# A change to a kernel

A Trainium2 kernel in Tile. Each change is traced through the code before it is run; then its result is given, and at the end why.

## The inputs

From the reference program:

~~~python
D_MODEL = 1024
BATCH = 1
SEQ = 1024
DEPTH = 1
RET_HEADS = 4
RET_QK_DIM = 128
RET_V_DIM = 256
RET_CHUNK = 128
RET_QK_W = RET_HEADS * RET_QK_DIM
RET_V_W = RET_HEADS * RET_V_DIM
NA_HEADS = 8
NA_HEAD_DIM = 64
NA_W = NA_HEADS * NA_HEAD_DIM
GRID_W = 64
NA_WIN_ROWS = 8
NA_WIN_COLS = 16
NA_Q_BLOCK_COLS = 16
NA_K_BLOCK_COLS = 32
NA_REL_ROWS = 2 * NA_WIN_ROWS - 1
NA_REL_COLS = 2 * NA_WIN_COLS - 1
D_FF = 2816
RMS_EPS = 1e-6
ROPE_BASE = 10000.0
NEG_INF = -1e30
MIX_SPLITS = (RET_QK_W, RET_QK_W, RET_V_W, RET_V_W, NA_W, NA_W, NA_W, D_MODEL, D_MODEL)
MIX_IN_W = sum(MIX_SPLITS)
kernel_name = "hybrid_retention_natten_macaron_block"
_drawn_inputs = setup_inputs
def setup_inputs(seed: int = 0) -> dict:
    key = jax.random.key(seed)
    ks = jax.random.split(key, 20)
    f32 = jnp.float32
    def w(k, shape, fan_in):
        return jax.random.normal(k, (DEPTH,) + shape, f32) * (fan_in ** -0.5)
    def gain(k):
        return 1.0 + 0.05 * jax.random.normal(k, (DEPTH, D_MODEL), f32)
    gamma0 = 1.0 - 2.0 ** (-5.0 - np.arange(RET_HEADS, dtype=np.float32))
    logit0 = jnp.asarray(np.log(gamma0 / (1.0 - gamma0)), f32)
    return {
        "x": jax.random.normal(ks[0], (BATCH, SEQ, D_MODEL), f32),
        "ffn1_pre_norm": gain(ks[1]),
        "ffn1_w_in": w(ks[2], (D_MODEL, 2 * D_FF), D_MODEL),
        "ffn1_w_out": w(ks[3], (D_FF, D_MODEL), D_FF),
        "ffn1_post_norm": gain(ks[4]),
        "mix_pre_norm": gain(ks[5]),
        "w_mix_in": w(ks[6], (D_MODEL, MIX_IN_W), D_MODEL),
        "ret_decay_fwd": logit0[None] + 0.1 * jax.random.normal(ks[7], (DEPTH, RET_HEADS), f32),
        "ret_decay_bwd": logit0[None] + 0.1 * jax.random.normal(ks[8], (DEPTH, RET_HEADS), f32),
        "na_rel_bias": 0.02 * jax.random.normal(ks[9], (DEPTH, NA_HEADS, NA_REL_ROWS, NA_REL_COLS), f32),
        "w_ret_out": w(ks[10], (RET_V_W, D_MODEL), RET_V_W),
        "w_na_out": w(ks[11], (NA_W, D_MODEL), NA_W),
        "w_mix_out": w(ks[12], (D_MODEL, D_MODEL), D_MODEL),
        "mix_post_norm": gain(ks[13]),
        "ffn2_pre_norm": gain(ks[14]),
        "ffn2_w_in": w(ks[15], (D_MODEL, 2 * D_FF), D_MODEL),
        "ffn2_w_out": w(ks[16], (D_FF, D_MODEL), D_FF),
        "ffn2_post_norm": gain(ks[17]),
    }
def setup_inputs(seed=0):
    import zlib
    import numpy as np
    out = dict(_drawn_inputs(seed))
    spreads = {}
    factors = {'na_rel_bias': 8.0, 'ffn2_post_norm': 3.635}
    for name, (base, spread) in spreads.items():
        noise = np.random.default_rng([zlib.crc32(name.encode()), seed]).standard_normal(out[name].shape)
        drawn = base * np.exp(spread * noise) if base else spread * noise
        out[name] = __import__('jax').numpy.asarray(drawn.astype(out[name].dtype))
    for name, factor in factors.items():
        out[name] = (out[name] * factor).astype(out[name].dtype)
    return out
~~~

## The kernel

This version passes the check below. Parts that the changes do not touch are left out, as marked.

~~~python
from contextlib import ExitStack
import numpy as np
import concourse.bass as bass
import concourse.tile as tile
from concourse import mybir
from concourse.masks import make_identity
from concourse._compat import with_exitstack
F32 = mybir.dt.float32
F32R = mybir.dt.float32r
AF = mybir.ActivationFunctionType
ALU = mybir.AluOpType
AX = mybir.AxisListType
PSUM = bass.MemoryType.PSUM
DRAM = bass.MemoryType.DRAM
P = 128
D = 1024
S = 1024
KT = D // P
TT = S // P
DFF = 2816
FT = DFF // P
EPS = 1e-6
RH = 4
NHP = 4
NA_FILL = (12, 2, 2)
RET_FILL = (14, 2, 2, 4, 2, 3, 0, 1, 2)
FLIP_FILL = (8, 8, 8, 8, 2)
LOADS = (0, 2, 4, 6, 9, 12, 14, 17, 20, 23, 26, 29)
NA_UNITS = ((0, 0, 0), (3, 1, 0), (1, 0, 1), (1, 0, 2), (4, 1, 1), (4, 1, 2), (2, 0, 3), (5, 1, 3))
KEY_OFF = (0, 8, 24, 32)
RET_SCALE = 128 ** -0.5
class Core:
    def __init__(self, tc, const, wpool, psum, dram):
        self.tc, self.nc = tc, tc.nc
        self.const, self.wpool, self.psum, self.dram = const, wpool, psum, dram
        nc = self.nc
        self.ident = const.tile([P, P], F32, name="ident")
        make_identity(nc, self.ident)
        self.mhalf = const.tile([P, 8], F32, name="mhalf")
        nc.gpsimd.memset(self.mhalf, -0.5)
        self.small = None
    def split(self, h, l, src, scale=None, eng=None):
        nc = self.nc
        hf = h.bitcast(F32)
        if scale is None:
            nc.scalar.copy(h, src)
            (eng or nc.vector).tensor_tensor(l, src, hf, ALU.subtract)
        else:
            nc.scalar.activation(h, src, AF.Copy, scale=scale)
            nc.vector.scalar_tensor_tensor(l, src, scale, hf, op0=ALU.mult, op1=ALU.subtract)
    def store(self, dst, src):
        self.nc.gpsimd.dma_start(dst, src)
    def raw(self, src, n=D):
        raw = self.wpool.tile([P, D], F32, tag="wraw", name="wraw", bufs=3)
        self.nc.sync.dma_start(raw[:, :n], src)
        return raw
    def piece(self, src, eng=None):
        h = self.wpool.tile([P, 512], F32R, tag="wh", name="wh", bufs=8)
        l = self.wpool.tile([P, 512], F32R, tag="wl", name="wl", bufs=8)
        self.split(h, l, src, eng=eng)
        return h, l
    def load_w(self, src):
        raw = self.raw(src)
        return [self.piece(raw[:, b * 512:(b + 1) * 512]) for b in range(2)]
    def mm3(self, ps, a, b, start, stop):
        mm = self.nc.tensor.matmul
        mm(ps, a[0], b[0], start=start, stop=False)
        mm(ps, a[0], b[1], start=False, stop=False)
        mm(ps, a[1], b[0], start=False, stop=stop)
    def bank(self, tag="ps", bufs=6):
        return self.psum.tile([P, 512], F32, tag=tag, name=tag, bufs=bufs)
    def rstd(self, ms, n):
        r = self.small.tile([P, 8], F32, tag="rstd", name="rstd", bufs=4)
        self.nc.gpsimd.tensor_tensor(r[:, :n], ms, self.mhalf[:, :n], ALU.pow)
        return r
    def norm_T(self, x, gain, t, pool, put, ss=None):
        nc = self.nc
        xn = pool.tile([P, D], F32, tag="tmp", name="tmp", bufs=3)
        if ss is None:
            ss = self.small.tile([P, 3], F32, tag="ss3", name="ss3", bufs=6)
            for b in range(2):
                bs = slice(b * 512, (b + 1) * 512)
                nc.scalar.activation(xn[:, bs], x[:, bs], AF.Square, scale=1.0 / 32.0, accum_out=ss[:, b:b + 1])
        with self.tc.high_priority(offset=100):
            nc.vector.tensor_scalar(ss[:, 2:3], ss[:, 0:1], ss[:, 1:2], EPS, ALU.add, ALU.add)
            r = self.rstd(ss[:, 2:3], 1)
        for b in range(2):
            bs = slice(b * 512, (b + 1) * 512)
            nc.vector.scalar_tensor_tensor(xn[:, bs], x[:, bs], r[:, 0:1], gain[:, bs], op0=ALU.mult, op1=ALU.mult)
        return lambda: self.flip([xn[:, :512], xn[:, 512:]], t, put)
    def flip(self, halves, t, put, tag="pt", bufs=2):
        for g, h in enumerate(halves):
            pt = self.bank(tag, bufs)
            for j in range(4):
                self.nc.tensor.transpose(pt[:, j * P:(j + 1) * P], h[:, j * P:(j + 1) * P], self.ident)
            f = put(t, g, pt.rearrange("p (k t) -> p k t", k=4))
        return f
    def proj_T(self, w, xop, nk, bank, h):
        for k in range(nk):
            ks = slice((k % 4) * P, (k % 4 + 1) * P)
            self.mm3(bank, [p[:, ks] for p in w[k // 4]], xop(k, h), k == 0, k == nk - 1)
    def out_proj(self, nk, lhs, wload, done, groups=((0, 1, 2), (3, 4, 5), (6, 7)), tail=3, lag=8, space=3):
        left = []
        def one(t, k, a, w):
            for e in [e for e in left if e[0] <= 0]:
                left.remove(e)
                f = e[1]()
                if f is not None:
                    left.append([2, f])
            for b in range(2):
                self.mm3(banks[t][b], a[t], w[b], k == 0, k == nk - 1)
            for e in left:
                e[0] -= 1
# ... lines 114 to 128 left out
class Filler:
    def __init__(self, gen):
        self.gen, self.marks = gen, set()
    def step(self):
        m = next(self.gen, "end")
        if m == "end":
            return False
        if m is not None:
            self.marks.add(m)
        return True
    def __call__(self, n):
        for _ in range(n):
            if not self.step():
                return
    def until(self, mark):
        while mark not in self.marks:
            assert self.step()
    def drain(self):
        while self.step():
            pass
class Ep:
    def __init__(self, c, pool, post, pre, half, resid, dst, put):
        self.c, self.pool, self.half, self.resid, self.dst, self.put = c, pool, half, resid, dst, put
        nc = c.nc
        self.post = pool.tile([P, D], F32, tag="gpost", name="gpost", bufs=1)
        nc.sync.dma_start(self.post, post)
        self.pre = None
        if pre is not None:
            self.pre = pool.tile([P, D], F32, tag="gpre", name="gpre", bufs=1)
            nc.sync.dma_start(self.pre, pre)
    def __call__(self, t, banks):
        c, nc = self.c, self.c.nc
        y = self.pool.tile([P, D], F32, tag="tmp", name="tmp", bufs=3)
        x = self.pool.tile([P, D], F32, tag="epx", name="epx", bufs=2)
        nc.sync.dma_start(x, self.resid(t))
        ss = c.small.tile([P, 3], F32, tag="ss3", name="ss3", bufs=6)
# ... lines 165 to 170 left out
        sx = c.small.tile([P, 3], F32, tag="ss3", name="ss3", bufs=6)
# ... lines 172 to 181 left out
class Winograd:
    NAMES = ("a11", "a12", "a22", "s1", "s2", "s3", "s4")
    def __init__(self, c, pools, tmp, bufs, spill=None):
        self.c, self.tmp, self.spill, self.s3_on_pool = c, tmp, spill, ()
        self.pools, self.bufs, self.ops = dict(zip(self.NAMES, (pools[i] for i in (0, 0, 1, 2, 2, 2, 2)))), bufs, {}
    def op(self, n):
        if n not in self.ops:
            self.ops[n] = [self.pools[n].tile([P, 4, 512], F32R, tag="x", name=f"{n}{q}",
                                              bufs=self.bufs[self.NAMES.index(n)]) for q in "hl"]
        return self.ops[n]
    def part(self, n, ts):
        return [q[:, :, ts] for q in self.op(n)]
    def put(self, t, g, pt):
# ... lines 195 to 199 left out
        def tmp():
            return self.tmp.tile([P, 4, P], F32, tag="cmb", name="cmb", bufs=4)
# ... lines 202 to 212 left out
        a21, s3 = self.a21, self.s3
        s1 = a21 if self.spill is None else tmp()
        c.split(*self.part("a22", ts), pt)
        nc.vector.tensor_tensor(s1, pt, a21, ALU.add)
        c.split(*self.part("s3", ts), s3)
        nc.vector.tensor_tensor(s3, pt, s3, ALU.subtract)
        c.split(*self.part("s1", ts), s1)
        c.split(*self.part("s2", ts), s3)
        nc.gpsimd.tensor_tensor(s3, h2, s3, ALU.subtract)
        nc.gpsimd.tensor_tensor(s3, s3, l2, ALU.add)
        return lambda: c.split(*self.part("s4", ts), s3, eng=nc.gpsimd)
def xslice(xop):
    def f(k, h):
        s = slice(h * 512, (h + 1) * 512)
        return xop[0][k // 4][:, k % 4, s], xop[1][k // 4][:, k % 4, s]
    return f
class Pairs:
    def __init__(self, c, x, srcs, held, saved=0):
        self.c, self.x, self.srcs, self.held, self.saved = c, x, srcs, held, saved
        self.begun = {}
        self.last = None
    def product(self, a, b, eng=None):
        bank = self.c.bank()
        ah, al = self.x.op(a)
        b = self.c.piece(b, eng)
        for k in range(4):
            self.c.mm3(bank, [p[:, k * P:(k + 1) * P] for p in b], (ah[:, k], al[:, k]), k == 0, k == 3)
        return bank
    def leads(self):
        for i in range(self.held):
            g = self.c.raw(self.srcs[i][0])
            self.begun[i] = []
            for j, a in enumerate(("a11", "a12")):
                self.begun[i].append(self.c.bank())
                b = self.c.piece(g[:, j * 512:(j + 1) * 512])
                ah, al = self.x.op(a)
                for k in range(4):
                    self.c.mm3(self.begun[i][j], [p[:, k * P:(k + 1) * P] for p in b], (ah[:, k], al[:, k]),
                               k == 0, k == 3)
                    yield
    def lead(self, save=None, between=(), on_pool=()):
        n = self.held + self.saved
        for i in (*range(self.held, n), *range(self.held)):
            if i in self.begun:
                continue
            g = self.c.raw(self.srcs[i][0])
            eng = self.c.nc.gpsimd if i in on_pool else None
            ps = [self.product("a11", g[:, :512], eng), self.product("a12", g[:, 512:], eng)]
            if between:
                f = between.pop(0)()
                if f is not None:
                    between.append(f)
            if i >= self.held:
                sb = [save(), save()]
                for a, b in zip(sb, ps):
                    for p, s in self.pieces(a):
                        self.c.nc.scalar.copy(p, b[:, s])
                ps = sb
            self.begun[i] = ps
    @staticmethod
    def pieces(a):
        a = a if isinstance(a, list) else [a]
        n = 512 // len(a)
        return [(p, slice(j * n, (j + 1) * n)) for j, p in enumerate(a)]
    def behind(self, e):
        if self.last is not None:
            self.c.tc.add_manual_dep(e.ins, self.last.name, mybir.DependencyInfo(
                mybir.DependencyClass.NoSync, mybir.DependencyReason.DATA), reason="order")
    def run(self, i, out, done):
        c, nc = self.c, self.c.nc
        tt = nc.vector.tensor_tensor
        g, u = (c.raw(a) for a in self.srcs[i])
        b11, b21, b12, b22 = g[:, :512], g[:, 512:], u[:, :512], u[:, 512:]
        t1, t3, t4 = b11, b12, b21
        t2 = c.wpool.tile([P, 512], F32, tag="t2", name="t2", bufs=1)
        p1 = self.begun[i][0] if i in self.begun else self.product("a11", b11)
        c11 = out(0)
        for p, s in self.pieces(p1):
            nc.scalar.copy(c11[:, s], p)
        self.behind(tt(t1, b12, b11, ALU.subtract))
        tt(t2, b22, t1, ALU.subtract)
        p6 = self.product("s2", t2)
        c12 = out(2)
        tt(c12, p6, c11, ALU.add)
        p2 = self.begun[i][1] if i in self.begun else self.product("a12", b21)
        for p, s in self.pieces(p2):
            tt(c11[:, s], p, c11[:, s], ALU.add)
        done(0)
        self.behind(tt(t3, b22, b12, ALU.subtract))
        p7 = self.product("s3", t3)
        c21 = out(1)
        self.last = tt(c21, p7, c12, ALU.add).ins
        p5 = self.product("s1", t1)
        c22 = out(3)
        tt(c22, p5, c21, ALU.add)
        tt(c12, p5, c12, ALU.add)
        done(3)
        tt(t4, b21, t2, ALU.subtract)
        p4 = self.product("a22", t4)
        tt(c21, p4, c21, ALU.add)
        done(1)
        p3 = self.product("s4", b22)
        tt(c12, p3, c12, ALU.add)
        done(2)
def ffn_in(c, pairs, pool, put):
    nc = c.nc
    for i in range(FT):
        gate = [pool.tile([P, 512], F32, tag=f"c{j}", name=f"c{j}", bufs=2) for j in range(2)]
        gt = pool.tile([P, S], F32, tag="gt", name="gt", bufs=3)
        up = gt[:, :512], gt[:, 512:]
        def done(j):
            if j < 2:
                nc.scalar.activation(gate[j], gate[j], AF.Silu)
            if j in (1, 2):
                nc.vector.tensor_tensor(up[j % 2], gate[j % 2], up[j % 2], ALU.mult)
        pairs.run(i, (*gate, *up).__getitem__, done)
        put(i, gt)
class LeftFactors:
    order = [j + h * FT // 2 for j in range(FT // 2) for h in range(2)]
    def __init__(self, c, tmp, dst):
        self.c, self.tmp, self.dst = c, tmp, dst
    def __call__(self, i, gt):
        c, eng, j = self.c, self.c.nc.gpsimd, i // 2
# ... lines 336 to 338 left out
        a11, a21, a12, a22 = self.a11, self.a21, gt[:, 512:], gt[:, :512]
        s = [self.tmp.tile([P, 4, P], F32, tag="cmb", name="cmb", bufs=4).rearrange("p k t -> p (k t)")
# ... lines 341 to 346 left out
class Blocks:
    def __init__(self, c, pools, raws):
        self.c, self.pools, self.raws, self.n = c, pools, raws, 0
    def __call__(self, src):
        p = self.pools[self.n % len(self.pools)]
        self.n += 1
        r = p.tile([P, 512], F32, tag="graw", name="graw", bufs=self.raws[p is not self.pools[0]])
        self.c.nc.sync.dma_start(r, src)
        a = [p.tile([P, 512], F32R, tag=g, name=g, bufs=self.pools.count(p)) for g in ("gh", "gl")]
        self.c.split(*a, r)
        return a
class Epilogue:
    def __init__(self, c, pool, post, pre, resid, dst, put):
        self.c, self.resid, self.dst, self.put = c, resid, dst, put
        self.src = post, pre
        self.post, self.pre = (None if g is None else pool.tile([P, D], F32, name=f"gain{i}")
                               for i, g in enumerate(self.src))
        ss = [c.small.tile([P, 6], F32, tag="ss4", name="ss4", bufs=TT) for _ in range(TT)]
        self.ss = [(s[:, :3], s[:, 3:]) for s in ss]
    def gains(self):
        for g, src in zip((self.post, self.pre), self.src):
            if g is not None:
                self.c.nc.sync.dma_start(g, src)
    def square(self, t, b, h, junk, out=None, eng=None):
        c = self.c
        c.nc.scalar.activation(junk, h, AF.Square, scale=1.0 / 16.0, accum_out=self.ss[t][0][:, b:b + 1])
        (eng or c.nc.gpsimd).tensor_tensor(h if out is None else out, h, self.post[:, b * 512:(b + 1) * 512], ALU.mult)
    def steps(self, t, x, halves):
        c, nc = self.c, self.c.nc
        ss, sx = self.ss[t]
# ... lines 377 to 394 left out
def ffn_out(c, tiles, q, blocks, w_out, gl, ep, side={}):
    nc = c.nc
    NK = FT // 2
    tt, add = nc.vector.tensor_tensor, nc.gpsimd.tensor_tensor
    spare = [t[2][:, 3] for b in tiles for t in b]
    later, rest, flips, xs = [], [], [], {}
    def quad(k, i, j):
        return tiles[i][j][k // 4][:, k % 4]
    def load(i, j, n):
        m = min(4, NK - 4 * n)
        nc.sync.dma_start(tiles[i][j][n][:, :m], w_out[2 * i + j][:, n * 2048:n * 2048 + m * 512]
                          .rearrange("p (k f) -> p k f", k=m))
    def xload(t):
        if t < 4 or ep.pre is None:
            tile = (tiles[0][1] + tiles[0][0])[t // 2]
            xs[t] = tile[:, t % 2 * 2:t % 2 * 2 + 2].rearrange("p k f -> p (k f)")
            nc.sync.dma_start(xs[t], ep.resid(t))
        else:
            xs[t] = c.raw(ep.resid(t))
    order = []
    def sub(out, a, b):
        e = nc.gpsimd.tensor_tensor(out, a, b, ALU.subtract).ins
        if order:
            c.tc.add_manual_dep(e, order[-1].name, mybir.DependencyInfo(
                mybir.DependencyClass.NoSync, mybir.DependencyReason.DATA), reason="order")
        order.append(e)
    def t1(k):
        sub(quad(k, 0, 0), quad(k, 0, 1), quad(k, 0, 0))
    def t2(k):
        sub(spare[k % 4], quad(k, 1, 1), quad(k, 0, 0))
    def t3(k):
        sub(quad(k, 0, 1), quad(k, 1, 1), quad(k, 0, 1))
    def t4(k):
        t2(k)
        sub(quad(k, 0, 0), quad(k, 1, 0), spare[k % 4])
    def p1(u, b):
        nc.scalar.copy(q[0][:, u], b)
    def p6(u, b):
        tt(q[1][:, u], b, q[0][:, u], ALU.add)
    def p5(u, b):
        nc.scalar.copy(q[2][:, u], b)
    def p7(u, b):
        tt(q[3][:, u], b, q[1][:, u], ALU.add)
        def more():
            xload(u)
            add(q[1][:, u], q[1][:, u], q[2][:, u], ALU.add)
            add(q[2][:, u], q[3][:, u], q[2][:, u], ALU.add)
            ep.square(u, 1, q[2][:, u], spare[u])
        later.extend((more, None))
    def p4(u, b):
        tt(q[3][:, u], b, q[3][:, u], ALU.add)
        ep.square(u, 0, q[3][:, u], b)
        later.extend(stages(u, (q[3][:, u], q[2][:, u])))
    def stages(t, halves):
        g = ep.steps(t, xs[t], halves)
        f = []
        return [lambda: next(g), lambda: next(g)] + [
            lambda: f.append(next(g)), lambda: f[0](*(("ps", 6) if i < 6 else ("pt", 2)))] * (ep.pre is not None)
    def p2(u, b):
        tt(q[0][:, u], b, q[0][:, u], ALU.add)
        ep.square(4 + u, 0, q[0][:, u], b)
# ... lines 456 to 471 left out
    def b11(k):
        if k < 4:
            if k % 2 == 0:
                raws.append(c.raw(w_out[0][:, k * 512:(k + 2) * 512]))
            return raws[-1][:, k % 2 * 512:k % 2 * 512 + 512]
        return quad(k, 0, 0)
# ... lines 478 to 487 left out
    def prepare(n):
        for f, n0 in zip((t1, t2, t3, t4), (8, 19, 24, 30)):
            if 0 <= n - n0 < NK:
                f(n - n0)
    def operand(n):
        if n < len(steps) and n not in operands:
            i, k = steps[n]
            operands[n] = blocks(gl[products[i][0]][:, k * 512:(k + 1) * 512]), c.piece(products[i][1](k))
    def one(u, k, a, b):
        c.mm3(banks[u], [p[:, u * P:(u + 1) * P] for p in a], b, k == 0, k == NK - 1)
# ... lines 498 to 529 left out
def stream(c, pool, src):
    def lhs(k, toks):
        n = len(toks) * P
        p0 = toks[0] * P
        raw = pool.tile([P, 384], F32, tag="graw", name="graw", bufs=2)
        h = pool.tile([P, 384], F32R, tag="gh", name="gh", bufs=3)
        l = pool.tile([P, 384], F32R, tag="gl", name="gl", bufs=3)
        c.nc.sync.dma_start(raw[:, :n], src(k)[:, p0:p0 + n])
        c.split(h[:, :n], l[:, :n], raw[:, :n])
        return {t: (h[:, j * P:(j + 1) * P], l[:, j * P:(j + 1) * P]) for j, t in enumerate(toks)}
    return lhs
def na_cores(c, pool, d, bias, fill, n0, n1, n2, side={}):
    nc = c.nc
    kop, qraw, qop, vop, ots, bts = {}, {}, {}, {}, {}, {}
    def qload(hp):
        qraw[hp] = [pool.tile([P, S], F32, tag="qraw", name="qraw", bufs=2) for _ in range(2)]
        for e in range(2):
            for half in range(2):
                nc.sync.dma_start(qraw[hp][e][64 * half:64 * half + 64], d["nq"][hp][64 * e:64 * e + 64])
    def qsplit(hp, cb):
        qop[hp, cb] = []
        for e in range(2):
            q = [pool.tile([P, 16, 16], F32R, tag=f"q{e}{p}", name=f"q{p}", bufs=2) for p in "hl"]
            c.split(*q, qraw[hp][e].rearrange("p (r c) -> p r c", c=64)[:, :, 16 * cb:16 * cb + 16], scale=0.125)
            qop[hp, cb].append([p.rearrange("p r c -> p (r c)") for p in q])
    def load(hp):
        kr = pool.tile([P, S], F32, tag="kraw", name="kraw", bufs=1)
        nc.sync.dma_start(kr, d["nk"][hp])
        kop[hp] = [pool.tile([P, S], F32R, tag=f"k{e}", name=f"k{e}", bufs=2) for e in range(2)]
        for e in range(2):
            es, es_ = slice(64 * e, 64 * e + 64), slice(64 - 64 * e, 128 - 64 * e)
            for b in range(2):
                bs = slice(b * 512, b * 512 + 512)
                c.split(kop[hp][e][es, bs], kop[hp][e][es_, bs], kr[es, bs], eng=nc.gpsimd if hp and b else None)
    def vload(hp, cb):
        vr = pool.tile([P, 4, P], F32, tag="vraw", name="vraw", bufs=1)
        vh = pool.tile([P, 4, P], F32R, tag="vh", name="vh", bufs=2)
        vl = pool.tile([P, 4, P], F32R, tag="vl", name="vl", bufs=2)
        nc.sync.dma_start(vr, d["nvg"][cb][:, :, hp * P:(hp + 1) * P].rearrange("t p d -> p t d"))
        c.split(vh, vl, vr)
        vop[hp, cb] = vh, vl
    def scores(hp, var, rg, cb):
        if (hp, var) not in bts:
            bts[hp, var] = pool.tile([P, 2, 384], F32, tag="bt", name="bt", bufs=2)
            nc.sync.dma_start(bts[hp, var], bias[hp, var])
        bt = bts[hp, var]
        s = pool.tile([P, 2, 384], F32, tag="s", name="s", bufs=2)
        st = c.small.tile([P, 6], F32, tag="nast", name="nast", bufs=4)
# ... lines 578 to 589 left out
        rc = c.small.tile([P, 2], F32, tag="ss", name="ss", bufs=4)
# ... lines 591 to 594 left out
    def flip(s):
        pth = pool.tile([P, 6, P], F32R, tag="pth", name="pth", bufs=2)
        ptl = pool.tile([P, 6, P], F32R, tag="ptl", name="ptl", bufs=2)
        for g in range(2):
            pt = c.bank("pt", 2)
            for j in range(3):
                i = 3 * g + j
                nc.tensor.transpose(pt[:, j * P:(j + 1) * P], s[:, i % 2, (i // 2) * P:(i // 2 + 1) * P], c.ident)
            c.split(pth[:, 3 * g:3 * g + 3], ptl[:, 3 * g:3 * g + 3],
                    pt[:, :384].rearrange("p (k t) -> p k t", k=3))
        return pth, ptl
    def values(hp, rg, cb, pt):
        if hp not in ots:
            ots[hp] = pool.tile([P, 16, 64], F32, tag="ot", name="ot", bufs=2)
# ... lines 609 to 620 left out
    s, pt = {}, {}
# ... lines 622 to 651 left out
class Decays:
    def __init__(self, c, pool, logits, tabs):
        nc = c.nc
        t = pool.tile([P, 8, 6], F32, name="dect")
        x = pool.tile([P, 8], F32, name="decx")
        nc.sync.dma_start(x, logits)
        a, e, z, w, s, lg = (t[:, :, i] for i in range(6))
        nc.vector.tensor_scalar(a, x, -1.0, None, ALU.mult)
        nc.vector.tensor_tensor(a, a, x, ALU.min)
        nc.scalar.activation(e, a, AF.Exp)
        nc.vector.tensor_scalar(w, e, 2.0, None, ALU.add)
        nc.vector.reciprocal(w, w)
        nc.vector.tensor_tensor(z, e, w, ALU.mult)
        nc.vector.tensor_tensor(w, z, z, ALU.mult)
        nc.vector.memset(s, 1.0 / 17.0)
        for n in (15, 13, 11, 9, 7, 5, 3, 1):
            nc.vector.tensor_tensor(s, s, w, ALU.mult)
            nc.vector.tensor_scalar(s, s, 1.0 / n, None, ALU.add)
        nc.vector.tensor_tensor(s, s, z, ALU.mult)
        nc.vector.tensor_scalar(lg, x, 0.0, None, ALU.min)
        nc.vector.scalar_tensor_tensor(lg, s, -2.0, lg, op0=ALU.mult, op1=ALU.add)
        self.lg = lg
        tb = pool.tile([P, 4], F32, name="dectb")
        nc.sync.dma_start(tb, tabs[:, 256:260])
        df = pool.tile([P, 2, P], F32, name="decd")
        nc.sync.dma_start(df.rearrange("p a b -> p (a b)"), tabs[:, :256])
        self.qd = pool.tile([P, 2, RH], F32, name="decq")
        self.kd = pool.tile([P, 2, RH], F32, name="deck")
        self.gc = pool.tile([P, 2, RH], F32, name="decg")
        self.dm = pool.tile([P, RH, P], F32, name="decm")
        for b in range(2):
            ls = lg[:, 4 * b:4 * b + 4]
            nc.vector.tensor_scalar(self.qd[:, b], ls, tb[:, b:b + 1], None, ALU.mult)
            nc.vector.tensor_scalar(self.kd[:, b], ls, tb[:, 2 + b:3 + b], None, ALU.mult)
            nc.vector.tensor_scalar(self.gc[:, b], ls, 128.0, None, ALU.mult)
        for h in range(RH):
            nc.vector.tensor_scalar(self.dm[:, h], df[:, 0], lg[:, h:h + 1], None, ALU.mult)
            nc.vector.scalar_tensor_tensor(self.dm[:, h], df[:, 1], lg[:, 4 + h:5 + h], self.dm[:, h],
                                           op0=ALU.mult, op1=ALU.add)
        for q in (self.qd, self.kd, self.gc, self.dm):
            nc.scalar.activation(q, q, AF.Exp)
        for q in (self.kd, self.dm):
            nc.vector.tensor_scalar(q, q, RET_SCALE, None, ALU.mult)
def rotate(eng, t, x, cos, sin):
    eng.tensor_tensor(t[0:64], x[64:128], sin[64:128], ALU.mult)
    eng.tensor_tensor(t[64:128], x[0:64], sin[0:64], ALU.mult)
    eng.tensor_tensor(x, x, cos, ALU.mult)
    eng.tensor_tensor(x, x, t, ALU.add)
def ret_cores(c, pool, spool, d, dec, fill, n):
    nc = c.nc
    NC = TT
    def load(h):
        raw = {}
        for q in "kq":
            raw[q] = pool.tile([P, S], F32, tag=f"{q}raw", name=f"{q}raw", bufs=1)
            nc.sync.dma_start(raw[q], d[f"r{q}"][h])
        return raw
    def split_qk(raw):
        ops = {q: [pool.tile([P, S], F32R, tag=f"{q}{p}", name=f"{q}{p}", bufs=1) for p in "hl"] for q in "kq"}
        for b in range(2):
            bs = slice(b * 512, (b + 1) * 512)
            for q in "kq":
                c.split(*[o[:, bs] for o in ops[q]], raw[q][:, bs])
        return ops
    def vchunks(h):
        vraw = {}
        def get(cc):
            if cc not in vraw:
                c0 = cc // 2 * 2
                vr = pool.tile([P, 2, 256], F32, tag="vraw", name="vraw", bufs=3)
                nc.sync.dma_start(vr, d["rv"][c0:c0 + 2, :, h * 256:(h + 1) * 256].rearrange("c p d -> p c d"))
                vraw[c0], vraw[c0 + 1] = vr[:, 0], vr[:, 1]
            v = [pool.tile([P, 256], F32R, tag=f"v{q}", name=f"v{q}", bufs=3) for q in "hl"]
            c.split(*v, vraw.pop(cc))
            return v
        return get
    def kdec(h, b, k):
        kd = [pool.tile([P, NC, P], F32R, tag=f"kd{q}", name=f"kd{q}", bufs=1) for q in "hl"]
        def half(g):
            pt = c.bank("pt", 2)
            for j in range(4):
                nc.tensor.transpose(pt[:, j * P:(j + 1) * P], k[:, (4 * g + j) * P:(4 * g + j + 1) * P], c.ident)
            c.split(*[q[:, 4 * g:4 * g + 4] for q in kd], pt.rearrange("p (k t) -> p k t", k=4),
                    scale=dec.kd[:, b, h:h + 1])
        return kd, half
    def update(h, b, kd, cc, v, old, new):
        up = c.bank()[:, :256]
        c.mm3(up, [q[:, cc] for q in kd], v, True, True)
        if old is None:
            nc.scalar.copy(new, up)
        else:
            nc.vector.scalar_tensor_tensor(new, old, dec.gc[:, b, h:h + 1], up, op0=ALU.mult, op1=ALU.add)
    def state(st, b):
        s = [pool.tile([P, 256], F32R, tag=f"s{b}{q}", name=f"s{b}{q}", bufs=2) for q in "hl"]
        c.split(*s, st)
        return s
    def scores(h, ops, cc):
        cs = slice(cc * P, (cc + 1) * P)
        sc = c.bank()[:, :P]
        c.mm3(sc, [o[:, cs] for o in ops["k"]], [o[:, cs] for o in ops["q"]], True, True)
        a = pool.tile([P, P], F32, tag="a", name="a", bufs=2)
        ap = [pool.tile([P, P], F32R, tag=f"a{q}", name=f"a{q}", bufs=2) for q in "hl"]
        nc.vector.tensor_tensor(a, sc, dec.dm[:, h], ALU.mult)
        c.split(*ap, a)
        return ap
    def norm(h, cc, cross, inner):
        y = pool.tile([P, 256], F32, tag="y", name="y", bufs=2)
        yn = pool.tile([P, 256], F32, tag="yn", name="yn", bufs=3)
# ... lines 760 to 766 left out
        ss = c.small.tile([P, 2], F32, tag="ss", name="ss", bufs=4)
        nc.scalar.activation(yn, y, AF.Square, scale=1.0 / 16.0, accum_out=ss[:, 0:1])
        nc.vector.tensor_scalar(ss[:, 1:2], ss[:, 0:1], EPS, None, ALU.add)
        r = c.rstd(ss[:, 1:2], 1)
        nc.scalar.activation(yn, y, AF.Copy, scale=r[:, 0:1])
        return yn
    def store(h, cc, yn):
        cs = slice(cc * P, (cc + 1) * P)
        rg = spool.tile([P, 2, P], F32, tag="rg", name="rg", bufs=2)
        nc.sync.dma_start(rg, d["rg"][2 * h:2 * h + 2, :, cs].rearrange("k p t -> p k t"))
        pt = c.bank("pt", 2)
        for j in range(2):
            nc.tensor.transpose(pt[:, j * P:(j + 1) * P], yn[:, j * P:(j + 1) * P], c.ident)
        nc.vector.tensor_tensor(rg, pt[:, :256].rearrange("p (k t) -> p k t", k=2), rg, ALU.mult)
        c.store(d["ry"][2 * h:2 * h + 2, :, cs].rearrange("k p t -> p k t"), rg)
    left = []
    raw = load(0)
# ... lines 784 to 786 left out
    for h in range(RH):
        fill(n[1])
        half(0)
        sb = pool.tile([P, NC, 256], F32, tag="sb", name="sb", bufs=1)
# ... lines 791 to 801 left out
        raw = load(h + 1) if h + 1 < RH else None
# ... lines 803 to 807 left out
        for cc in range(NC):
# ... lines 809 to 815 left out
            if cc < NC - 1:
                old, st = st, pool.tile([P, 256], F32, tag="st", name="st", bufs=2)
# ... lines 818 to 823 left out
            if cc > 0:
                c.mm3(cross[:, :256], q, sf, True, True)
            left.append((h, cc, norm(h, cc, cross, inner)))
            if cc < NC - 1:
                v = vget(cc + 1)
# ... lines 829 to 838 left out
@with_exitstack
def trunk_layer(ctx: ExitStack, tc, x, g1a, w1i, w1o, g1b, gma, wmt, wnv, wrv, logits, dtab, rope, bias,
                wro, wno, wmo, gmb, g2a, w2i, w2o, g2b, out):
    nc = tc.nc
    const = ctx.enter_context(tc.tile_pool(name="const", bufs=1))
    wpool = ctx.enter_context(tc.tile_pool(name="w", bufs=1))
    psum = ctx.enter_context(tc.tile_pool(name="psum", bufs=1, space=PSUM))
    dram = ctx.enter_context(tc.tile_pool(name="dram", bufs=1, space=DRAM))
    edge = ctx.enter_context(tc.tile_pool(name="edge", bufs=1, side="right"))
    c = Core(tc, const, wpool, psum, dram)
    c.small = const
    edge.tile([P, 120], F32, name="edge")
    const.tile([P, 8], F32, name="pad")
    def dt(name, shape):
        return dram.tile(shape, F32, name=name)
    gl = [{n: dt(f"g{i}{n}", [P, FT // 2 * 512]) for n in Winograd.NAMES} for i in range(2)]
    x1, x2 = dt("x1", [S, D]), dt("x2", [S, D])
    d = {
        "a21": dt("a21", [P, 4, 512]),
        "nq": dt("nq", [NHP, P, S]), "nk": dt("nk", [NHP, P, S]), "nv": dt("nv", [16, 64, 512]), "nvg": dt("nvg", [4, 4, P, 512]),
        "no": dt("no", [NHP, P, S]), "rq": dt("rq", [RH, P, S]), "rk": dt("rk", [RH, P, S]),
        "rv": dt("rv", [TT, P, D]), "rg": dt("rg", [8, P, S]), "ry": dt("ry", [8, P, S]),
        "sr": dt("sr", [8, P, S]), "sn": dt("sn", [8, P, S]), "z": dt("z", [8, P, S]), "m": dt("m", [8, P, S]),
    }
    def rows(a):
        return lambda t: a[t * P:(t + 1) * P, :]
    right, left = ExitStack(), ExitStack()
    def pool(stack, name, side="left"):
        return stack.enter_context(tc.tile_pool(name=name, bufs=1, side=side))
    apool = pool(right, "a1", "right")
    early = pool(right, "early", "right")
    wx = Winograd(c, (apool,) * 3, early, (14,) * 7)
    with tc.tile_pool(name="norm1", bufs=1) as ep:
        g = ep.tile([P, D], F32, tag="gpre", name="gpre", bufs=1)
        nc.sync.dma_start(g, g1a)
        for t in range(TT):
            xt = ep.tile([P, D], F32, tag="epx", name="epx", bufs=3)
            nc.sync.dma_start(xt, x[t * P:(t + 1) * P, :])
            f = c.norm_T(xt, g, t, ep, wx.put)()
            if f is not None:
                f()
        fin = Pairs(c, wx, [(w1i[i], w1i[FT + i]) for i in LeftFactors.order], 3, 3)
        fin.lead(lambda: early.tile([P, 512], F32, tag="lead", name="lead", bufs=6), on_pool=(3, 4, 5, 0))
    g0 = pool(left, "gl10")
    with tc.tile_pool(name="fin1", bufs=1) as fp:
        ffn_in(c, fin, fp, LeftFactors(c, early, gl[0]))
    right.close()
    spool = pool(left, "s1")
    x0pool = pool(right, "x0", "right")
    x1_stack = ExitStack()
    x1pool = pool(x1_stack, "x1", "right")
    wx = Winograd(c, (x0pool, x1pool, spool), None, (4, 4, 2, 8, 8, 8, 8), d["a21"])
    ep_stack, g_stack = ExitStack(), ExitStack()
    ep = pool(ep_stack, "ep1")
    g1 = pool(g_stack, "gl11")
    b11, b12, b21, b22 = ([p.tile([P, 4, 512], F32, tag="x", name="x", bufs=n) for p, n in q] for q in (
        ((x0pool, 4),) * 3, ((x1pool, 2), (x1pool, 2), (x0pool, 4)), ((spool, 8),) * 3, ((spool, 8),) * 3))
    q = [p.tile([P, 4, 512], F32, tag="x", name="q", bufs=n) for p, n in ((ep, 2), (ep, 2), (spool, 8), (spool, 8))]
# ... lines 897 to 901 left out
    wx.tmp = pool(g_stack, "cmb1")
    a21 = []
    def xh(t, k):
        return a21 if (t, k) == (1, 0) else wx.op(("a11", "a12", None, "a22")[2 * t + k])
    def vproj(src, groups, done):
        for toks in groups:
            banks = {t: c.bank() for t in toks}
            for k in range(KT):
                if k % 2 == 0:
                    w = ahead.pop(k // 2) if k // 2 in ahead else c.load_w(src[k // 2])
                for t in toks:
                    tt = slice((t % 4) * P, (t % 4 + 1) * P)
                    c.mm3(banks[t], [q[:, k % 4, tt] for q in xh(t // 4, k // 4)], w[k % 2], k == 0, k == KT - 1)
                    yield
            for t in toks:
                done(t, banks[t])
    evpool = []
    def ev():
        return evpool[0].tile([P, S], F32, tag="ev", name="ev", bufs=3)
    def done_nv(t, b):
        e = evpool[0].tile([P, 512], F32, tag="ev", name="ev", bufs=6 if len(evpool) == 1 else 4)
        nc.scalar.copy(e, b)
        c.store(d["nv"][2 * t:2 * t + 2].rearrange("r c d -> (r c) d"), e)
    def done_rv(j):
        def f(t, b):
            e = ev()
            nc.scalar.copy(e[:, :512], b)
            c.store(d["rv"][t][:, j * 512:(j + 1) * 512], e[:, :512])
        return f
# ... lines 931 to 936 left out
    def first():
        yield from vproj(wnv, ((0, 1, 2, 3),), done_nv)
        yield from mx.leads()
# ... lines 940 to 949 left out
    with tc.tile_pool(name="pa", bufs=1) as pa:
# ... lines 951 to 953 left out
        def half():
            return pa.tile([P, 512], F32, tag="ev", name="ev", bufs=6)
        tabs = [[pa.tile([P, 512], F32, tag="tab", name="tab", bufs=4) for _ in range(2)] for _ in range(2)]
# ... lines 957 to 959 left out
        for i, (_, _, f, g, fn) in enumerate(jobs):
            parts = {}
            def part(j):
                parts[j] = half()
                return parts[j]
            def done(j):
                h = j % 2
                if fn == "rotary":
                    rotate(turners[j], half(), parts[j], *tabs[h])
                elif fn is not None:
                    nc.scalar.activation(parts[j], parts[j], fn)
                c.store((f, g)[j // 2][:, h * 512:(h + 1) * 512], parts[j])
            mx.run(i, part, done)
            if i == 2:
                x1pool = pool(x1_stack, "x1b", "right")
                a21[:] = [x1pool.tile([P, 4, 512], F32R, name=f"a21{q}") for q in "hl"]
# ... lines 976 to 987 left out
    mix.tile([P, 40], F32, name="pad")
# ... lines 989 to 1000 left out
        hs = slice(halves[0] * 512, halves[-1] * 512 + 512)
        c.store(dst[:, hs], e[:, hs])
    def products():
# ... lines 1004 to 1014 left out
        oop = [opool.tile([P, 4, S], F32R, name=f"o{q}") for q in "hl"]
# ... lines 1016 to 1034 left out
    with tc.tile_pool(name="na", bufs=1) as na:
# ... lines 1036 to 1038 left out
    with tc.tile_pool(name="ret", bufs=1) as ret:
# ... lines 1040 to 1042 left out
    yop = [[ypool.tile([P, 4, S], F32R, tag="xy", name="xy", bufs=4) for _ in range(2)] for _ in range(2)]
# ... lines 1044 to 1051 left out
        raw = c.raw(d["ry"][k])
        c.split(yop[0][k // 4][:, k % 4], yop[1][k // 4][:, k % 4], raw)
    for i0 in (0, 3, 6):
        tiles = range(i0, min(i0 + 3, 8))
        m, z, w, banks = {}, {}, {}, {}
        for i in tiles:
            w[i] = wr.pop(i) if i in wr else c.load_w(wro[i])
            banks[i] = [c.bank() for _ in range(2)]
            for q, name, src in ((m, "m", "sr"), (z, "z", "z")):
                q[i] = ro.tile([P, S], F32, tag=name, name=name, bufs=4)
                nc.sync.dma_start(q[i], d[src][i])
        def one(i, k):
            ks = slice((k % 4) * P, (k % 4 + 1) * P)
            for h in range(2):
                c.mm3(banks[i][h], [p[:, ks] for p in w[i][k // 4]], xslice(yop)(k, h), k == 0, k == KT - 1)
# ... lines 1067 to 1080 left out
    apool = pool(a_stack, "a2", "right")
    cmb = pool(left, "cmb2")
    wx = Winograd(c, (apool,) * 3, cmb, (14,) * 7)
    wx.s3_on_pool = (4, 5)
    with tc.tile_pool(name="ep2", bufs=1) as ep:
        rest = c.out_proj(KT, stream(c, gs, lambda k: d["m"][k]), lambda k: c.load_w(wmo[k]),
                          Ep(c, ep, gmb, g2a, False, rows(x1), rows(x2), wx.put))
        fin = Pairs(c, wx, [(w2i[i], w2i[FT + i]) for i in LeftFactors.order], 3, 1)
        def save():
            return [gs.tile([P, 384], F32, tag=n, name=n, bufs=3)[:, :256] for n in ("gh", "gl")]
# ... lines 1091 to 1093 left out
    with tc.tile_pool(name="fin2", bufs=1) as fp:
# ... lines 1095 to 1099 left out
    tiles = [[[w2.tile([P, 4, 512], F32, tag="x", name="x", bufs=12) for _ in range(3)] for _ in range(2)]
             for _ in range(2)]
    with tc.tile_pool(name="out2", bufs=1) as op:
        q = [op.tile([P, 4, 512], F32, tag="q", name="q", bufs=4) for _ in range(4)]
# ... lines 1104 to 1106 left out
def _consts():
    f = np.float32
    i = np.arange(P)
    dtab = np.zeros((P, 260), f)
    dtab[:, :P] = np.maximum(i[None, :] - i[:, None], 0)
    dtab[:, P:256] = np.maximum(i[:, None] - i[None, :], 0)
    dtab[:, 256], dtab[:, 257], dtab[:, 258], dtab[:, 259] = i + 1, P - i, P - 1 - i, i
    inv = (f(1.0) / (f(10000.0) ** np.linspace(0.0, 1.0, 64, dtype=f))).astype(f)
    ang = (np.arange(S, dtype=f)[:, None] * inv[None, :]).astype(f).T
    cos, sin = np.cos(ang).astype(f), np.sin(ang).astype(f)
    rope = np.stack([np.concatenate([cos, cos]), np.concatenate([sin, -sin])], axis=1)
    return dtab, np.ascontiguousarray(rope)
def _bias_tiles(rel):
# ... lines 1120 to 1131 left out
    return out
def _tiles_T(w, k):
    return np.ascontiguousarray(w.reshape(k, P, -1, P).transpose(2, 1, 0, 3).reshape(-1, P, k * P))
def _quads(w):
    k, f = w.shape
    return np.ascontiguousarray(w.reshape(2, k // 256, P, 2, f // 2).transpose(0, 3, 2, 1, 4).reshape(4, P, -1))
def kernel(**inputs):
    import concourse.bacc as _bacc
    from concourse.bass_utils import run_bass_kernel_spmd as _run
    a = {n: np.asarray(v)[0] for n, v in inputs.items()}
    def gain(n):
        return np.ascontiguousarray(np.broadcast_to(a[n][None], (P, D)))
    wm = a["w_mix_in"]
    wt = np.concatenate([wm[:, 0:1024], wm[:, 2048:4096], wm[:, 4608:6656]], axis=1)
    dtab, rope = _consts()
    logits = np.concatenate([a["ret_decay_fwd"], a["ret_decay_bwd"]])
    wno = _tiles_T(a["w_na_out"], 4).reshape(4, 2, P, 512).transpose(0, 2, 1, 3).reshape(4, P, D)
    arrays = [
        a["x"], gain("ffn1_pre_norm"), _tiles_T(a["ffn1_w_in"], KT), _quads(a["ffn1_w_out"]),
        gain("ffn1_post_norm"), gain("mix_pre_norm"), _tiles_T(wt, KT),
        wm[:, 4096:4608].reshape(4, 2, P, 512).transpose(0, 2, 1, 3).reshape(4, P, D),
        wm[:, 1024:2048].reshape(4, 2, P, 2, 512).transpose(3, 0, 2, 1, 4).reshape(2, 4, P, D), np.broadcast_to(logits[None], (P, 8)), dtab, rope,
        _bias_tiles(a["na_rel_bias"]), _tiles_T(a["w_ret_out"], KT), wno, a["w_mix_out"].reshape(KT, P, D),
        gain("mix_post_norm"), gain("ffn2_pre_norm"), _tiles_T(a["ffn2_w_in"], KT),
        _quads(a["ffn2_w_out"]), gain("ffn2_post_norm"),
    ]
    nc = _bacc.Bacc("TRN2", target_bir_lowering=False, num_devices=1)
    feeds, args = {}, []
    for i, v in enumerate(arrays):
        v = np.ascontiguousarray(v)
        feeds[f"in_{i}_dram"] = v
        args.append(nc.dram_tensor(f"in_{i}_dram", v.shape, mybir.dt.from_np(v.dtype), kind="ExternalInput").ap())
    args.append(nc.dram_tensor("out_0_dram", (S, D), F32, kind="ExternalOutput").ap())
# ... lines 1165 to 1169 left out
~~~

## The check

Each version is built for the chip and then run in the instruction-level simulator with its race detector on. The run must end, and the outputs must be finite and agree with the reference within bounds. A version can fail by a data race, a semaphore race, a deadlock, NaN or inf, wrong values, a read of memory that it has not written, or a refusal by the build. The simulator fills memory that was never written with NaN and refuses most reads of bytes that still belong to an earlier tile. Tile gives a tile its slot at its first write; tiles of one tag take their slots in the order in which the code first writes them, while other ready work may be reordered; a deadlock over slots is found when the kernel is built.

## Change 1, to the kernel above

~~~diff
--- before.py
+++ after.py
@@ -62,8 +62,9 @@
     def load_w(self, src):
         raw = self.raw(src)
         return [self.piece(raw[:, b * 512:(b + 1) * 512]) for b in range(2)]
-    def mm3(self, ps, a, b, start, stop):
-        mm = self.nc.tensor.matmul
+    def mm3(self, ps, a, b, start, stop, more=False):
+        def mm(*q, **k):
+            self.nc.tensor.matmul(*q, **k, skip_group_check=more)
         mm(ps, a[0], b[0], start=start, stop=False)
         mm(ps, a[0], b[1], start=False, stop=False)
         mm(ps, a[1], b[0], start=False, stop=stop)
@@ -227,17 +228,24 @@
         return xop[0][k // 4][:, k % 4, s], xop[1][k // 4][:, k % 4, s]
     return f
 class Pairs:
-    def __init__(self, c, x, srcs, held, saved=0):
-        self.c, self.x, self.srcs, self.held, self.saved = c, x, srcs, held, saved
+    def __init__(self, c, x, srcs, held, saved=0, roots=None):
+        self.c, self.x, self.srcs, self.held, self.saved, self.roots = c, x, srcs, held, saved, roots
         self.begun = {}
         self.last = None
-    def product(self, a, b, eng=None):
-        bank = self.c.bank()
+    def product(self, a, b, eng=None, bank=None, start=True):
+        bank = self.c.bank() if bank is None else bank
         ah, al = self.x.op(a)
         b = self.c.piece(b, eng)
         for k in range(4):
-            self.c.mm3(bank, [p[:, k * P:(k + 1) * P] for p in b], (ah[:, k], al[:, k]), k == 0, k == 3)
+            self.c.mm3(bank, [p[:, k * P:(k + 1) * P] for p in b], (ah[:, k], al[:, k]),
+                       start and k == 0, k == 3, not start)
         return bank
+    def chain(self, i, tile, bank, eng=None):
+        g = self.c.raw(self.srcs[i][0])
+        self.product("a11", g[:, :512], eng, bank)
+        self.c.nc.scalar.copy(tile, bank)
+        self.product("a12", g[:, 512:], eng, bank, start=False)
+        self.begun[i] = tile, bank
     def leads(self):
         for i in range(self.held):
             g = self.c.raw(self.srcs[i][0])
@@ -285,18 +293,28 @@
         b11, b21, b12, b22 = g[:, :512], g[:, 512:], u[:, :512], u[:, 512:]
         t1, t3, t4 = b11, b12, b21
         t2 = c.wpool.tile([P, 512], F32, tag="t2", name="t2", bufs=1)
+        roots = self.roots
         p1 = self.begun[i][0] if i in self.begun else self.product("a11", b11)
         c11 = out(0)
         for p, s in self.pieces(p1):
-            nc.scalar.copy(c11[:, s], p)
+            if roots is None:
+                nc.scalar.copy(c11[:, s], p)
+            else:
+                tt(c11[:, s], p, roots[:, s], ALU.mult)
         self.behind(tt(t1, b12, b11, ALU.subtract))
         tt(t2, b22, t1, ALU.subtract)
         p6 = self.product("s2", t2)
         c12 = out(2)
         tt(c12, p6, c11, ALU.add)
-        p2 = self.begun[i][1] if i in self.begun else self.product("a12", b21)
+        if i in self.begun:
+            p2 = self.begun[i][1]
+        else:
+            p2 = self.product("a12", b21, bank=None if roots is None else p1, start=roots is None)
         for p, s in self.pieces(p2):
-            tt(c11[:, s], p, c11[:, s], ALU.add)
+            if roots is None:
+                tt(c11[:, s], p, c11[:, s], ALU.add)
+            else:
+                tt(c11[:, s], p, roots[:, s], ALU.mult)
         done(0)
         self.behind(tt(t3, b22, b12, ALU.subtract))
         p7 = self.product("s3", t3)
@@ -836,8 +854,87 @@
     for e in left:
         fill(n[8])
         store(*e)
+def first_factors(c, pool, apool, wx, fin, x, xt, gain, roots, leads):
+    nc = c.nc
+    tt, stt = nc.vector.tensor_tensor, nc.vector.scalar_tensor_tensor
+    g = pool.tile([P, KT], F32, name="gcol")
+    nc.sync.dma_start(g, gain)
+    ones = pool.tile([P, P], F32, name="ones")
+    nc.gpsimd.memset(ones, 1.0)
+    ss = pool.tile([P, 3 * TT], F32, name="ss")
+    rows = [apool.tile([P, 2, D], F32, tag="x", name="rows", bufs=10) for _ in range(4)]
+    rows = [r[:, j] for r in rows for j in range(2)]
+    for n in ("a11", "a12"):
+        wx.ops[n] = [apool.tile([P, 4, 512], F32R, tag="raw", name=f"{n}{q}", bufs=4) for q in "hl"]
+    home = {q: apool.tile([P, 4, 512], F32, tag="x", name="home", bufs=10) for q in ((0, 0), (1, 0), (1, 1), (0, 1))}
+    for n in ("s2", "s3", "s1", "a22", "s4"):
+        wx.op(n)
+    op = wx.ops
+    s3, s4 = [], []
+    def tmp():
+        return wx.tmp.tile([P, 4, P], F32, tag="cmb", name="cmb", bufs=4).rearrange("p k t -> p (k t)")
+    def load(h, j):
+        for k in range(4):
+            nc.sync.dma_start(home[h, j][:, k], xt[h, 4 * j + k])
+    def raw_split(j, n):
+        for k in range(4):
+            c.split(op[n][0][:, k], op[n][1][:, k], home[0, j][:, k], scale=g[:, 4 * j + k:4 * j + k + 1])
+    def squares(h):
+        for t in range(4 * h, 4 * h + 4):
+            nc.sync.dma_start(rows[t], x[t * P:(t + 1) * P, :])
+            for b in range(2):
+                bs = slice(b * 512, (b + 1) * 512)
+                nc.scalar.activation(rows[t][:, bs], rows[t][:, bs], AF.Square, scale=1.0 / 32.0,
+                                     accum_out=ss[:, b * TT + t:b * TT + t + 1])
+    def root(h):
+        hs = slice(4 * h, 4 * h + 4)
+        ms = ss[:, 2 * TT + 4 * h:2 * TT + 4 * h + 4]
+        tt(ms, ss[:, hs], ss[:, TT + 4 * h:TT + 4 * h + 4], ALU.add)
+        nc.vector.tensor_scalar(ms, ms, EPS, None, ALU.add)
+        r = c.rstd(ms, 4)
+        pt = c.bank("pt", 2)
+        for t in range(4):
+            rb = pool.tile([P, P], F32, tag="rb", name="rb", bufs=4)
+            nc.vector.tensor_scalar(rb, ones, r[:, t:t + 1], None, ALU.mult)
+            nc.tensor.transpose(pt[:, t * P:(t + 1) * P], rb, c.ident)
+        nc.scalar.copy(roots[h], pt)
+    def scale(h, j, k):
+        a = home[h, j][:, k]
+        stt(a, a, g[:, 4 * j + k:4 * j + k + 1], roots[h], op0=ALU.mult, op1=ALU.mult)
+    load(0, 0)
+    raw_split(0, "a11")
+    fin.chain(0, leads[0], c.bank())
+    load(0, 1)
+    raw_split(1, "a12")
+    fin.chain(1, leads[1], c.bank())
+    squares(0)
+    root(0)
+    fin.chain(2, leads[2], c.bank())
+    squares(1)
+    root(1)
+    load(1, 0)
+    load(1, 1)
+    for i in (3, 4):
+        fin.chain(i, leads[i], c.bank())
+    fin.chain(5, leads[5], c.bank("pt", 2))
+    for k in range(4):
+        for h, j in ((0, 0), (1, 0), (1, 1)):
+            scale(h, j, k)
+        a11, a21, a22 = (home[q][:, k] for q in ((0, 0), (1, 0), (1, 1)))
+        s3.append(tmp())
+        tt(s3[k], a11, a21, ALU.subtract)
+        tt(a21, a21, a22, ALU.add)
+        tt(a11, a21, a11, ALU.subtract)
+    for k in range(4):
+        scale(0, 1, k)
+        s4.append(pool.tile([P, 512], F32, tag="s4", name="s4", bufs=4))
+        nc.gpsimd.tensor_tensor(s4[k], home[0, 1][:, k], home[0, 0][:, k], ALU.subtract)
+    for n, src in (("s2", home[0, 0]), ("s3", s3), ("s1", home[1, 0]), ("a22", home[1, 1]), ("s4", s4)):
+        for k in range(4):
+            c.split(op[n][0][:, k], op[n][1][:, k], src[k] if n in ("s3", "s4") else src[:, k],
+                    eng=nc.gpsimd if n == "s4" else None)
 @with_exitstack
-def trunk_layer(ctx: ExitStack, tc, x, g1a, w1i, w1o, g1b, gma, wmt, wnv, wrv, logits, dtab, rope, bias,
+def trunk_layer(ctx: ExitStack, tc, x, xt, g1a, w1i, w1o, g1b, gma, wmt, wnv, wrv, logits, dtab, rope, bias,
                 wro, wno, wmo, gmb, g2a, w2i, w2o, g2b, out):
     nc = tc.nc
     const = ctx.enter_context(tc.tile_pool(name="const", bufs=1))
@@ -867,18 +964,13 @@
         return stack.enter_context(tc.tile_pool(name=name, bufs=1, side=side))
     apool = pool(right, "a1", "right")
     early = pool(right, "early", "right")
-    wx = Winograd(c, (apool,) * 3, early, (14,) * 7)
+    wx = Winograd(c, (apool,) * 3, early, (10,) * 7)
+    roots = [early.tile([P, 512], F32, name="roots0")]
+    leads = [early.tile([P, 512], F32, name=f"lead{i}") for i in range(6)]
+    fin = Pairs(c, wx, [(w1i[i], w1i[FT + i]) for i in LeftFactors.order], 6, roots=roots[0])
     with tc.tile_pool(name="norm1", bufs=1) as ep:
-        g = ep.tile([P, D], F32, tag="gpre", name="gpre", bufs=1)
-        nc.sync.dma_start(g, g1a)
-        for t in range(TT):
-            xt = ep.tile([P, D], F32, tag="epx", name="epx", bufs=3)
-            nc.sync.dma_start(xt, x[t * P:(t + 1) * P, :])
-            f = c.norm_T(xt, g, t, ep, wx.put)()
-            if f is not None:
-                f()
-        fin = Pairs(c, wx, [(w1i[i], w1i[FT + i]) for i in LeftFactors.order], 3, 3)
-        fin.lead(lambda: early.tile([P, 512], F32, tag="lead", name="lead", bufs=6), on_pool=(3, 4, 5, 0))
+        roots.append(ep.tile([P, 512], F32, name="roots1"))
+        first_factors(c, ep, apool, wx, fin, x, xt, g1a, roots, leads)
     g0 = pool(left, "gl10")
     with tc.tile_pool(name="fin1", bufs=1) as fp:
         ffn_in(c, fin, fp, LeftFactors(c, early, gl[0]))
@@ -1147,7 +1239,7 @@
     logits = np.concatenate([a["ret_decay_fwd"], a["ret_decay_bwd"]])
     wno = _tiles_T(a["w_na_out"], 4).reshape(4, 2, P, 512).transpose(0, 2, 1, 3).reshape(4, P, D)
     arrays = [
-        a["x"], gain("ffn1_pre_norm"), _tiles_T(a["ffn1_w_in"], KT), _quads(a["ffn1_w_out"]),
+        a["x"], a["x"].T.reshape(KT, P, 2, 512).transpose(2, 0, 1, 3), a["ffn1_pre_norm"].reshape(KT, P).T, _tiles_T(a["ffn1_w_in"], KT), _quads(a["ffn1_w_out"]),
         gain("ffn1_post_norm"), gain("mix_pre_norm"), _tiles_T(wt, KT),
         wm[:, 4096:4608].reshape(4, 2, P, 512).transpose(0, 2, 1, 3).reshape(4, P, D),
         wm[:, 1024:2048].reshape(4, 2, P, 2, 512).transpose(3, 0, 2, 1, 4).reshape(2, 4, P, D), np.broadcast_to(logits[None], (P, 8)), dtab, rope,
~~~

### Trace

**Step 1, the hunks.**
- `mm3` gains `more`, handed on as `skip_group_check`.
- `Pairs` gains `roots`; `product` gains `bank` and `start`; `chain` is new. It touches a PSUM bank, a `leads` tile, and tags `wraw`, `wh`, `wl`.
- `run` multiplies `p1` and the P1+P2 sum by `roots`.
- `first_factors` is new: tags `x` (10) and `raw` (4) in `a1`, `cmb` in `early`, and small tiles in `norm1`.
- `trunk_layer`: the old norm loop and `lead` go; `roots0` and six `lead{i}` tiles come in, with `held` = 6.
- `kernel`: a transposed `x` is added, and the first gain becomes a column layout.

**Step 2, host layouts.** `a["x"].T.reshape(KT, P, 2, 512).transpose(2, 0, 1, 3)` is (2, 8, 128, 512), indexed by token half, feature tile, feature and token. `xt[h, 4*j+k]` is [128, 512] and fits `home[h, j][:, k]`. The gain `.reshape(KT, P).T` is (128, 8), and column 4j+k is the gain of that feature tile. The order x, xt, g1a agrees with the signature. The layouts match.

**Step 3, is the algebra the same?** `home[0,0]`, `[0,1]`, `[1,0]` and `[1,1]` are a11, a12, a21 and a22.
- For each k: s3 = a11−a21, then a21 := a21+a22 (s1), then a11 := s1−a11 (s2).
- s4 = `home[0, 1] - home[0, 0]` = a12−s2.
- The sources given to the splits are s2 from `home[0, 0]`, s1 from `home[1, 0]`, and a22 from `home[1, 1]`.

These are the factors `run` needs with t1..t4. The second loop reads `home[0, 0]` after the first has made it s2.

**Step 4, roots.** The squares use scale 1/32, so each term is divided by 1024. Column b·8+t holds half b. For h=1, `ms` is columns 20..23, summed from 4..7 and 12..15; EPS is added once. `rstd` takes the power of four columns on gpsimd, all in SBUF. `rb[tok, j]` = r[tok], so its transpose has r[tok] in column t·128+tok on every partition. That is the column order of the products. `ones` is memset, and all of `ss` that is read has been written.

**Step 5, raw operands.** `raw_split` makes a11 and a12 as g·x without the token factor. P1raw·roots is then P1, since roots depends only on the output column. In `run`, c11 = p1·roots; c12 = p6 + c11 uses the already scaled p6; c11 is then rewritten as (P1+P2)raw·roots. The rewrite follows the read by `tt(c12, p6, c11, ALU.add)`, and both are on vector. The later sums are unchanged, and `roots0` covers tokens 0..511, exactly those of c11.

**Step 6, does the reused bank accumulate?** First product: k=0 has start True, k=3 ends with stop True. Then comes a scalar or vector read. The second product has `start and k == 0` = False at every k. The Trainium skill's PSUM page says a matmul without `first_mm` adds where the bit is set, that reads leave the bits alone, and that a synchronised read of a partial sum is allowed. All 512 columns and 128 partitions were written by the first product. No other tile holds that bank in between, because the tile is still live. Tile makes the second product wait for the read of the same tile, so there is no bank collision. The group check is skipped only when `not start`; the ordinary calls pass False. The check stays on for those.

**Step 7, PSUM slots.** Chains 0..4 hold five `ps` banks. `root(0)` and `root(1)` take the two `pt` banks; chain 5 takes the third `pt` tile once `root(0)` has been copied out. `run(0)` gives p6 the sixth `ps` bank; its read frees it, and `begun[0][1]` is freed by the c11 multiply. p7, p5, p4 and p3 rotate through these two. After run 4 all six are free. Run 5 reads the `pt` bank. For run 6, p1 keeps its bank across p6 and the rest is one bank at a time. No cycle arises.

**Step 8, slots of tag `x`.** First writes come in this order: home00, home01, rows 0 and 1, rows 2 and 3, home10, home11. That is eight of ten.
- s2 h and l take the last two or freed row slots. s3 and s1 take four more, where the rows ended with their squares. Total 4 homes + 6 = 10.
- a22 h and l need two: home00 is free after the s2 split, and home01 after the s4 subtractions, which precede it in code.
- s4 h and l need two: home10 after the s1 split and home11 after the a22 split.

No writer waits for its own source. `raw` has four tiles in four slots, kept through `fin1`. `cmb` has four s3 tiles in four; `LeftFactors` reuses them after their splits. `s4` is four in four.

**Step 9, operands.** `scale` has two SBUF tensors and a [P,1] pointer. The split with pointer scale has the form `kdec` uses. Gpsimd touches only `s4`, `ones`, homes and operands, all in SBUF. `tt(c11[:, s], p, roots[:, s], ...)` has at most one PSUM input. Legal.

**Step 10, begun tiles.** `chain` stores (tile, bank). `pieces` wraps each as one 512-wide part. The copy into `leads[i]` lies between the two products, so it holds P1raw alone. `mx` and the second `fin` have `roots` None: `bank=None`, `start=True`, the former path.

**Step 11, space.** `a1`: 14·8192 = 114688 as before. `early`: 8192+2048+12288 = 22528, up 2048. `norm1` shrinks from 28 KiB to about 13 KiB. During `fin1`: `w` 47104, `fin1` 20480, `edge` 480, and `const` from visible tags about 1408. With `a1` and `early` that is 206688, against about 208 KiB, leaving about 6,150 for `gl10`. How many tiles `gl10` holds is set in left-out lines; one raw with one h/l pair (6144) would fit, and two raws (8192) would not. The total cannot be formed and stays a risk.

**Step 12, pool lifetimes.** `roots0` and the leads are in `early`, open until `right.close()` after `ffn_in`. `roots1` is in `norm1` and read last by the `scale` calls inside it.

**Step 13, weighing.** No certain fault appears. The riskiest new access is the second product into a bank already read; the live tile and the bits left set by `start and k == 0` of the first product close it. What remains is the unseen size of `gl10`, plus the acceptance of the reopened group. A pass is forecast.

Verdict before the run: it passes the check (chance of passing: 70 in 100).

### Result

The version read memory that it had not written, or went out of bounds.

~~~text
RuntimeError: Attempt to read data for sbuf tensor a12h_137 (id: 25) accessed memory that's uninitialized
~~~

## Trying a fix

The message names `a12h_137`, the high half of `wx.ops["a12"]`, made in `first_factors` from tag `raw`. The only writer of that tile is `raw_split(1, "a12")`. The new order is `raw_split(0, "a11")`, then `fin.chain(0, leads[0], c.bank())`, then `load(0, 1)` and `raw_split(1, "a12")`. But one `chain` call runs both products: `product("a11", ...)` and then `self.product("a12", g[:, 512:], eng, bank, start=False)`. So chain 0 reads `a12` when no earlier line has written it. A dependency follows program order, so nothing makes that matmul wait for the later split, and it meets NaN fill. The repair puts the load and split of `a12` before the first chain. Splitting `chain` in two would also do, but moving one call is smaller. Chains 1 to 5 already follow the split, and `s2`, `s3`, `s1`, `a22` and `s4` are all split before `ffn_in` reads them.

~~~diff
--- before.py
+++ after.py
@@ -904,7 +904,7 @@
     load(0, 0)
     raw_split(0, "a11")
-    fin.chain(0, leads[0], c.bank())
     load(0, 1)
     raw_split(1, "a12")
+    fin.chain(0, leads[0], c.bank())
     fin.chain(1, leads[1], c.bank())
     squares(0)
~~~

Both halves of `a11` and `a12` are now written before any product reads them. First writes of tags `x` and `raw` keep their order and all tile sizes stay, so the slots and space that the build accepted should hold. The failing run stopped early, so the reopened accumulation group, the transposed roots and the factor algebra are still unproven; a second fault there could have been hidden. The recounts of them hold, which makes a pass likely. Chance of passing: 86 in 100.

The patched version passed the check.

The pass confirms that the unwritten operand was the only fault the check found; the reopened bank and the slots held too, though not on a chip. The patch cures the fault. In code order it puts the load and the whole a12 split before chain 0's a11 product, which does not need them. The split need only stand before chain 0's a12 product.

## Why change 1 failed

Tile orders a read only after writes that stand earlier in the code. Here `op` returns the tiles already registered in `wx.ops`, and registering them writes nothing. Before the change the norm loop ran `wx.put` for all eight token tiles ahead of `fin.lead`, so the operands were likely complete; the split of a12 there is in left-out lines. A chip would meet the fault too (not run): by the code, stale SBUF bytes would be multiplied and added into the bank kept in `begun[0]`, giving a wrong c11 for block 0.

The trace in hindsight. Step 5 stopped short. Its "`raw_split` makes a11 and a12 as g·x" is true of the value, but it never checked the moment, so its "(P1+P2)raw·roots" was false for block 0. Steps 6, 7 and 10 then treated `chain` as two products without asking whether the second one's operand existed at chain 0. Step 8 listed the home writes as home00, home01 and left out that chain 0 stands between them. Step 9's "Gpsimd touches only" list was false too, without harm: `rstd` runs its power on gpsimd, over `ss`, `mhalf` and `r`, which are all in SBUF.

Expanding chain 0 in code order would have met its second product with `op["a12"]` allocated but unwritten.

Step 13's "No certain fault appears" was false, and the access it called riskiest, the second product into a bank already read, failed on its unwritten operand, not on the bank. The two risks kept in step 13 did not decide the case. The sum of 206688 bytes recounts correctly. The patched version keeps the same tiles and the same `start=False` product, so both risks stand there and passed the check.

To carry over. When a helper performs several products and a change interleaves its calls with the making of operands, expand the first call in code order and name the writer of every operand before each read. A tile already registered in a dictionary such as `wx.ops` is not thereby written.
